# A change to a kernel

A Trainium2 kernel in Tile. Each change is traced through the code before it is run; then its result is given, and at the end why.

## The inputs

From the reference program:

~~~python
D_MODEL = 2048
BATCH = 1
SEQ = 256
DEPTH = 1
MIX_WIDTH = D_MODEL
ATTN_WIDTH = MIX_WIDTH // 2
CONV_WIDTH = MIX_WIDTH - ATTN_WIDTH
DIFF_HEAD_DIM = 64
DIFF_V_DIM = 2 * DIFF_HEAD_DIM
N_DIFF_HEADS = ATTN_WIDTH // DIFF_V_DIM
IN_COLS = 3 * ATTN_WIDTH + 2 * CONV_WIDTH
CONV_KERNEL = 31
D_FF = 5632
ROPE_THETA = 10000.0
Q_BLOCK = 128
RMS_EPS = 1e-6
LN_EPS = 1e-5
FFN_RESIDUAL_WEIGHT = 0.5
N_MOD = 9
POS_OFFSET_MAX = 1024
kernel_name = 'hybrid_diffattn_conformer_macaron_block'
_drawn_inputs = setup_inputs
def setup_inputs(seed: int = 0) -> dict:
    key = jax.random.key(seed)
    ks = jax.random.split(key, 32)
    f32 = jnp.float32
    D, F, L = D_MODEL, D_FF, DEPTH
    def nrm(k, shape, s):
        return jax.random.normal(k, shape, f32) * s
    gate_offset = jnp.repeat(jnp.tile(jnp.array([0.0, 0.0, 1.0], f32), 3), D)
    positions = (jnp.arange(SEQ, dtype=jnp.int32)[None, :]
                 + jax.random.randint(ks[2], (BATCH, 1), 0, POS_OFFSET_MAX, dtype=jnp.int32))
    return {
        'x': nrm(ks[0], (BATCH, SEQ, D), 1.0),
        'c': nrm(ks[1], (BATCH, D), 1.0),
        'positions': positions,
        'w_ada': nrm(ks[3], (L, D, N_MOD * D), 0.1 * D ** -0.5),
        'b_ada': nrm(ks[4], (L, N_MOD * D), 0.02) + gate_offset,
        'ffn1_norm': 1.0 + nrm(ks[5], (L, D), 0.02),
        'ffn1_w_gu': nrm(ks[6], (L, D, 2 * F), D ** -0.5),
        'ffn1_w_down': nrm(ks[7], (L, F, D), F ** -0.5),
        'mix_norm': 1.0 + nrm(ks[8], (L, D), 0.02),
        'w_in': nrm(ks[9], (L, D, IN_COLS), D ** -0.5),
        'q_norm': 1.0 + nrm(ks[10], (L, DIFF_HEAD_DIM), 0.02),
        'k_norm': 1.0 + nrm(ks[11], (L, DIFF_HEAD_DIM), 0.02),
        'lambda_q1': nrm(ks[12], (L, DIFF_HEAD_DIM), 0.1),
        'lambda_k1': nrm(ks[13], (L, DIFF_HEAD_DIM), 0.1),
        'lambda_q2': nrm(ks[14], (L, DIFF_HEAD_DIM), 0.1),
        'lambda_k2': nrm(ks[15], (L, DIFF_HEAD_DIM), 0.1),
        'subln': 1.0 + nrm(ks[16], (L, DIFF_V_DIM), 0.02),
        'conv_w': nrm(ks[17], (L, CONV_KERNEL, CONV_WIDTH), CONV_KERNEL ** -0.5),
        'conv_b': nrm(ks[18], (L, CONV_WIDTH), 0.02),
        'conv_ln_g': 1.0 + nrm(ks[19], (L, CONV_WIDTH), 0.02),
        'conv_ln_b': nrm(ks[20], (L, CONV_WIDTH), 0.02),
        'w_out': nrm(ks[21], (L, MIX_WIDTH, D), MIX_WIDTH ** -0.5),
        'ffn2_norm': 1.0 + nrm(ks[22], (L, D), 0.02),
        'ffn2_w_gu': nrm(ks[23], (L, D, 2 * F), D ** -0.5),
        'ffn2_w_down': nrm(ks[24], (L, F, D), F ** -0.5),
    }
def setup_inputs(seed=0):
    import zlib
    import numpy as np
    out = dict(_drawn_inputs(seed))
    spreads = {}
    factors = {'ffn1_norm': 5.569,
     'mix_norm': 3.45,
     'q_norm': 6.116,
     'k_norm': 6.576,
     'lambda_q2': 200.0,
     'subln': 155.055,
     'conv_b': 14.206,
     'conv_ln_g': 179.092,
     'conv_ln_b': 186.564,
     'ffn2_norm': 29.802,
     'lambda_q1': 3.284}
    for name, (base, spread) in spreads.items():
        noise = np.random.default_rng([zlib.crc32(name.encode()), seed]).standard_normal(out[name].shape)
        drawn = base * np.exp(spread * noise) if base else spread * noise
        out[name] = __import__('jax').numpy.asarray(drawn.astype(out[name].dtype))
    for name, factor in factors.items():
        out[name] = (out[name] * factor).astype(out[name].dtype)
    return out
~~~

## The kernel

This version passes the check below. Parts that the changes do not touch are left out, as marked.

~~~python
from collections import deque
from contextlib import ExitStack
import numpy as np
import concourse.bass as bass
import concourse.tile as tile
from concourse import mybir
from concourse._compat import with_exitstack
F32 = mybir.dt.float32
F32R = mybir.dt.float32r
BF16 = mybir.dt.bfloat16
I32 = mybir.dt.int32
AF = mybir.ActivationFunctionType
ALU = mybir.AluOpType
AX = mybir.AxisListType
P = 128
D = 2048
S = 256
NT = 2
KT = 16
F = 5632
NCH = 22
NFT = 44
# ... lines 23 to 28 stand in the diff
NEG = -1e30
_COLS = {}
def _cols():
    pos = 0
    for name, n in (("bada", 144), ("n1", 16), ("nm", 16), ("n2", 16), ("convw", 8 * CK), ("convb", 8),
                    ("lng", 8), ("lnb", 8), ("subln", 1), ("qn", DH), ("kn", DH), ("lam", 4 * DH),
                    ("inv", 32), ("ident", P), ("mask", P)):
        _COLS[name] = (pos, n)
        pos += n
    return pos
NCOLS = _cols()
@with_exitstack
def block_kernel(ctx: ExitStack, tc: tile.TileContext, x_in, c_in, pos_in, w_ada, small, w_gu1, w_dn1,
                 w_in, w_out, w_gu2, w_dn2, out):
    nc = tc.nc
    const = ctx.enter_context(tc.tile_pool(name="const", bufs=1))
    blkp = ctx.enter_context(tc.tile_pool(name="blkp", bufs=34))
    rawp = ctx.enter_context(tc.tile_pool(name="rawp", bufs=4))
    whp = ctx.enter_context(tc.tile_pool(name="whp", bufs=3))
    wlp = ctx.enter_context(tc.tile_pool(name="wlp", bufs=3))
    tmpp = ctx.enter_context(tc.tile_pool(name="tmpp", bufs=6))
    smp = ctx.enter_context(tc.tile_pool(name="smp", bufs=8))
    accp = ctx.enter_context(tc.tile_pool(name="accp", bufs=6, space=bass.MemoryType.PSUM))
    tpp = ctx.enter_context(tc.tile_pool(name="tpp", bufs=2, space=bass.MemoryType.PSUM))
    uid = [0]
    def nm(s):
        uid[0] += 1
        return f"{s}_{uid[0]}"
    def blk(shape, dtype=F32):
        return blkp.tile(shape, dtype, tag="blk", name=nm("blk"))
    def tmp(shape, dtype=F32):
        return tmpp.tile(shape, dtype, tag="tmp", name=nm("tmp"))
    def sm(shape, tag="sm"):
        return smp.tile(shape, F32, tag=tag, name=nm(tag))
    def acc_tile(shape=(P, 512)):
        return accp.tile(list(shape), F32, tag="acc", name=nm("acc"))
# ... lines 65 to 76 stand in the diff
    ident = col("ident")
    identb = const.tile([P, P], BF16, name="identb")
    nc.vector.tensor_copy(out=identb, in_=ident)
    maskb = const.tile([P, P], BF16, name="maskb")
    nc.vector.tensor_copy(out=maskb, in_=col("mask"))
    half = const.tile([P, 8], F32, name="half")
    nc.gpsimd.memset(half, -0.5)
    def rstd_of(ss, n, count, eps):
        nc.vector.tensor_scalar(out=ss, in0=ss, scalar1=1.0 / count, scalar2=eps, op0=ALU.mult, op1=ALU.add)
        nc.gpsimd.tensor_tensor(out=ss, in0=ss, in1=half[:, :n], op=ALU.pow)
    bg = deque()
    def fill(n):
        while n > 0 and bg:
            bg.popleft()()
            n -= 1
    def drain():
        while bg:
            bg.popleft()()
    ada_cols = {}
    def ada(j):
# ... lines 97 to 99 left out
        raw = rawp.tile([P, D], F32, tag="raw", name=nm("raw"))
        nc.sync.dma_start(out=raw, in_=w_ada[j])
        nc.vector.tensor_tensor_reduce(out=raw, in0=raw, in1=c_bc, scale=1.0, scalar=0.0, op0=ALU.mult,
                                       op1=ALU.add, accum_out=ada_cols[g][:, j % 8:j % 8 + 1])
        if j % 8 == 7:
            p0 = _COLS["bada"][0]
            nc.vector.tensor_add(out=ada_cols[g], in0=ada_cols[g], in1=cst[:, p0 + 8 * g:p0 + 8 * g + 8])
    ada_next = [0]
    credit = [0.0]
    def ada_until(j):
        while ada_next[0] < j:
            ada(ada_next[0])
            ada_next[0] += 1
    def ada_share(r, limit):
        credit[0] += r
        while credit[0] >= 1.0:
            credit[0] -= 1.0
            if ada_next[0] < limit:
                ada(ada_next[0])
                ada_next[0] += 1
    mods = {}
    def modulation(base, kb, norm):
        key = (base, kb)
        if key not in mods:
            a = ada_cols[(base + 8 * kb) // 8].rearrange("p (k two) -> p two k", two=2)
            G = const.tile([P, 4], F32, name=f"G{base}_{kb}")
            nc.vector.scalar_tensor_tensor(out=G, in0=a[:, 0, :], scalar=1.0, in1=col(norm)[:, 4 * kb:4 * kb + 4],
                                           op0=ALU.add, op1=ALU.mult)
            SH = const.tile([P, 4], F32, name=f"SH{base}_{kb}")
            nc.vector.tensor_copy(out=SH, in_=a[:, 1, :])
            mods[key] = (G, SH)
        return mods[key]
    def gate(base, scale):
        res = []
        for pr in range(2):
            b = blk([P, 2, 512])
            for i in range(2):
                n = 2 * pr + i
                tp = tp_tile((P, 4, P))
                for j in range(4):
                    g = base + 4 * n + j
                    nc.tensor.transpose(tp[:, j, :], ada_cols[g // 8][:, g % 8:g % 8 + 1].to_broadcast([P, P]), ident)
# ... lines 142 to 155 stand in the diff
    def mm3(acc, a, w, start, stop):
        ah, al = a
        wh, wl = w
# ... lines 159 to 226 stand in the diff
            tp = tp_tile((P, 2, S))
            for t in range(NT):
                nc.vector.tensor_add(out=p[:, t, :], in0=accs[t], in1=p[:, t, :])
                nc.scalar.activation(out=p[:, t, :256], in_=p[:, t, :256], func=AF.Silu)
                nc.vector.tensor_mul(out=p[:, t, 256:], in0=p[:, t, :256], in1=p[:, t, 256:])
                for i in range(2):
                    nc.tensor.transpose(tp[:, i, t * P:(t + 1) * P], p[:, t, 256 + i * P:256 + (i + 1) * P], ident)
            a = blk([P, 2, 2, S], F32R)
            split_from_psum(tp, a[:, 0], a[:, 1])
            aT[c] = a
        groups = [[0, 1, 2]] + [[c] for c in range(3, NCH)]
        pend = []
# ... lines 239 to 296 stand in the diff
    for t in range(NT):
        nc.vector.tensor_scalar(out=ang[:, t, :], in0=col("inv"), scalar1=pos_f[:, t:t + 1], scalar2=None,
                                op0=ALU.mult)
    trig = tmp([P, 2, NT, 32])
    two_pi = 2.0 * np.pi
    pieces, rest = [], two_pi
    for bits in (5, 13, 21):
        v = float(np.floor(rest * 2.0 ** bits) / 2.0 ** bits)
        pieces.append(v)
        rest -= v
    pieces.append(float(np.float32(rest)))
    magic = 1.5 * 2.0 ** 23
    for i, (quarter, shift) in enumerate(((0.25, np.pi / 2), (0.0, 0.0))):
        kq = tmp([P, NT, 32])
        nc.vector.tensor_scalar(out=kq, in0=ang, scalar1=1.0 / two_pi, scalar2=quarter, op0=ALU.mult, op1=ALU.add)
        nc.vector.tensor_scalar(out=kq, in0=kq, scalar1=magic, scalar2=None, op0=ALU.add)
        nc.vector.tensor_scalar(out=kq, in0=kq, scalar1=-magic, scalar2=None, op0=ALU.add)
        r = trig[:, i]
        src = ang
        for v in pieces:
            nc.vector.scalar_tensor_tensor(out=r, in0=kq, scalar=-v, in1=src, op0=ALU.mult, op1=ALU.add)
            src = r
        if shift:
            nc.vector.tensor_scalar(out=r, in0=r, scalar1=shift, scalar2=None, op0=ALU.add)
# ... lines 321 to 323 left out
    for name, sc in (("qn", 0.125), ("kn", 1.0)):
        g = col(name)
        gc = const.tile([P, NT, DH], F32, name=f"gc_{name}")
        gs = const.tile([P, NT, DH], F32, name=f"gs_{name}")
        for t in range(NT):
            for h2 in range(2):
                o = slice(32 * h2, 32 * h2 + 32)
                r = slice(32 - 32 * h2, 64 - 32 * h2)
                nc.vector.scalar_tensor_tensor(out=gc[:, t, o], in0=trig[:, 0, t, :], scalar=sc, in1=g[:, o],
                                               op0=ALU.mult, op1=ALU.mult)
                nc.vector.scalar_tensor_tensor(out=gs[:, t, o], in0=trig[:, 1, t, :], scalar=sc if h2 else -sc,
                                               in1=g[:, r], op0=ALU.mult, op1=ALU.mult)
        gcs[name] = (gc, gs)
    lam_p = col("lam")
    lsum = const.tile([P, 2], F32, name="lsum")
    for i in range(2):
        lt = tmp([P, DH])
        nc.vector.tensor_tensor_reduce(out=lt, in0=lam_p[:, 2 * i * DH:(2 * i + 1) * DH],
                                       in1=lam_p[:, (2 * i + 1) * DH:(2 * i + 2) * DH], scale=1.0, scalar=0.0,
                                       op0=ALU.mult, op1=ALU.add, accum_out=lsum[:, i:i + 1])
# ... lines 344 to 358 stand in the diff
        ct = 2 * cc + i
        y = ytile[ct // 4][:, ct % 4, :]
        p0 = _COLS["convw"][0] + ct * CK + j
        w = cst[:, p0:p0 + 1]
# ... lines 363 to 369 stand in the diff
        tp = tp_tile((P, 2, S))
        for t in range(NT):
            sg = tmp([P, 256])
            nc.scalar.activation(out=sg, in_=accs[t][:, 256:], func=AF.Sigmoid)
            u = tmp([P, 256])
            nc.vector.tensor_mul(out=u, in0=accs[t][:, :256], in1=sg)
            for i in range(2):
                nc.tensor.transpose(tp[:, i, t * P:(t + 1) * P], u[:, i * P:(i + 1) * P], ident)
        ub = blk([P, 2, S + CK - 1])
        nc.gpsimd.memset(ub[:, :, :CK - 1], 0.0)
        nc.scalar.copy(out=ub[:, :, CK - 1:], in_=tp)
        upad[cc] = ub
# ... lines 382 to 388 stand in the diff
            dst = blk([P, 4, S])
            qT[g] = dst
        else:
            dst = [blk([P, 4, S]) for _ in range(2)]
            nc.gpsimd.memset(dst[0][DH:, :, :], 0.0)
            nc.gpsimd.memset(dst[1][:DH, :, :], 0.0)
            kz[g] = dst
        for t in range(NT):
            a3 = accs[t].rearrange("p (h d) -> p h d", d=DH)
            sq = tmp([P, 8, DH])
            nc.scalar.activation(out=sq, in_=a3, func=AF.Square)
# ... lines 400 to 405 stand in the diff
            for h2 in range(2):
                o = slice(32 * h2, 32 * h2 + 32)
                r = slice(32 - 32 * h2, 64 - 32 * h2)
# ... lines 409 to 415 stand in the diff
                nc.tensor.transpose(tp[:, i, :], Af[:, i * P:(i + 1) * P], ident)
            ts = slice(t * P, (t + 1) * P)
            if name == "q":
                nc.scalar.copy(out=dst[:, :, ts], in_=tp)
            else:
                nc.scalar.copy(out=dst[0][:DH, :, ts], in_=tp[:DH])
                nc.scalar.copy(out=dst[1][DH:, :, ts], in_=tp[DH:])
    def v_chunk(g, accs):
        v = blk([P, NT, 512])
        for t in range(NT):
            nc.scalar.copy(out=v[:, t, :], in_=accs[t])
# ... lines 427 to 433 stand in the diff
            for kb in range(nk):
                o = sc[:, m, kb * P:(kb + 1) * P]
                nc.tensor.matmul(o, qT[g][:, hh_, qb * P:(qb + 1) * P], kz[g][m][:, hh_, kb * P:(kb + 1) * P],
                                 start=True, stop=kb != qb)
                if kb == qb:
# ... lines 439 to 460 stand in the diff
        for kb in range(nk):
            nc.tensor.matmul(av[:, hh_, :], aTs[:, kb, :], vv[g][:, kb, hh_ * P:(hh_ + 1) * P],
                             start=kb == 0, stop=kb == nk - 1)
        if hh_ == 3:
            sq = tmp([P, 4, P])
            nc.scalar.activation(out=sq, in_=av, func=AF.Square)
            rs = sm([P, 4], "rs4")
            nc.vector.tensor_reduce(out=rs, in_=sq, axis=AX.X, op=ALU.add)
            rstd_of(rs, 4, 2 * DH, RMS_EPS)
            on = tmp([P, 4, P])
            nc.vector.tensor_mul(out=on, in0=av, in1=rs.unsqueeze(2).to_broadcast([P, 4, P]))
            tp2 = tp_tile((P, 4, P))
            for i in range(4):
                nc.tensor.transpose(tp2[:, i, :], on[:, i, :], ident)
            if mh[g] is None:
                mh[g], ml[g] = blk([P, 4, S], F32R), blk([P, 4, S], F32R)
            ts = slice(qb * P, (qb + 1) * P)
            hi = mh[g][:, :, ts]
            nc.scalar.activation(out=hi, in_=tp2, func=AF.Identity, scale=sl)
# ... lines 480 to 490 stand in the diff
        for b in range(2):
            nc.vector.tensor_sub(out=ytile[b], in0=ytile[b], in1=mean.unsqueeze(1).to_broadcast([P, 4, S]))
# ... lines 493 to 504 stand in the diff
            for i in range(4):
                nc.scalar.activation(out=ytile[b][:, i, :], in_=ytile[b][:, i, :], func=AF.Silu,
                                     scale=cst[:, g0 + i:g0 + i + 1], bias=cst[:, b0 + i:b0 + i + 1])
# ... lines 508 to 586 stand in the diff
    g = {k: np.asarray(v) for k, v in inputs.items()}
    def cols(v, n):
        return v.reshape(n, P).T
    order = []
    for sh, sc, gt in ((0, 1, 2), (3, 4, 5), (6, 7, 8)):
        for k in range(KT):
            order += [(sc, k), (sh, k)]
        order += [(gt, k) for k in range(KT)]
    rows = [m * KT + k for m, k in order]
    w_ada = g["w_ada"][0].T.reshape(144, P, D)[rows]
    b_ada = g["b_ada"][0].reshape(144, P)[rows].T
    def rep(v):
        return np.broadcast_to(v.reshape(1, -1), (P, v.size))
    inv = (10000.0 ** (-np.arange(0, DH, 2, dtype=np.float64) / DH)).astype(np.float32)
    mask = np.where(np.arange(P)[None, :] <= np.arange(P)[:, None], 0.0, NEG).astype(np.float32)
    conv_w = g["conv_w"][0].T.reshape(8, P, CK).transpose(1, 0, 2).reshape(P, 8 * CK)
    parts = {
        "bada": b_ada, "n1": cols(g["ffn1_norm"][0], 16), "nm": cols(g["mix_norm"][0], 16),
        "n2": cols(g["ffn2_norm"][0], 16), "convw": conv_w, "convb": cols(g["conv_b"][0], 8),
        "lng": cols(g["conv_ln_g"][0], 8), "lnb": cols(g["conv_ln_b"][0], 8), "subln": cols(g["subln"][0], 1),
        "qn": rep(g["q_norm"][0]), "kn": rep(g["k_norm"][0]),
        "lam": rep(np.concatenate([g["lambda_q1"][0], g["lambda_k1"][0], g["lambda_q2"][0], g["lambda_k2"][0]])),
        "inv": rep(inv), "ident": np.eye(P, dtype=np.float32), "mask": mask,
    }
    small = np.concatenate([parts[n] for n in _COLS], axis=1)
    def tiles(w, cols_list):
        k = w.shape[0]
        w4 = w.reshape(k // 512, 4, P, -1)
        res = np.empty((len(cols_list), k // 512, P, 4, 512), w.dtype)
        for i, cl in enumerate(cols_list):
            o = 0
            for a, b in cl:
                res[i, :, :, :, o:o + b - a] = w4[..., a:b].transpose(0, 2, 1, 3)
                o += b - a
        return res.reshape(len(cols_list), k // 512, P, 2048)
# ... lines 622 to 631 stand in the diff
        "w_gu2": tiles(g["ffn2_w_gu"][0], gu), "w_dn2": tiles(g["ffn2_w_down"][0], dn),
    }
def kernel(**inputs):
    import concourse.bacc as bacc
    from concourse.bass_utils import run_bass_kernel_spmd
    nc = bacc.Bacc("TRN2", target_bir_lowering=False, num_devices=1, dynamic_dma_scratch_size=1024)
    arrays, args = {}, []
    for name, a in _layout(inputs).items():
        arrays[f"in_{name}_dram"] = a
        args.append(nc.dram_tensor(f"in_{name}_dram", a.shape, mybir.dt.from_np(a.dtype), kind="ExternalInput").ap())
    o = nc.dram_tensor("out_0_dram", (S, D), F32, kind="ExternalOutput").ap()
    with tile.TileContext(nc) as tc:
        block_kernel(tc, *args, o)
    r = run_bass_kernel_spmd(nc, [arrays], core_ids=[0])
    return r.results[0]["out_0_dram"].reshape(1, S, D)
~~~

## The check

Each version is built for the chip and then run in the instruction-level simulator with its race detector on. The run must end, and the outputs must be finite and agree with the reference within bounds. A version can fail by a data race, a semaphore race, a deadlock, NaN or inf, wrong values, a read of memory that it has not written, or a refusal by the build. The simulator fills memory that was never written with NaN and refuses most reads of bytes that still belong to an earlier tile. Tile gives a tile its slot at its first write; tiles of one tag take their slots in the order in which the code first writes them, while other ready work may be reordered; a deadlock over slots is found when the kernel is built.

## Change 1, to the kernel above

~~~diff
--- before.py
+++ after.py
@@ -23,6 +23,7 @@
 H = 8
 DH = 64
 CK = 31
+TAPS = 7
 RMS_EPS = 1e-6
 LN_EPS = 1e-5
 LAM_INIT = 0.8 - 0.6 * float(np.exp(-0.3 * 0))
@@ -65,12 +66,20 @@
     def tp_tile(shape=(P, 512)):
         return tpp.tile(list(shape), F32, tag="tp", name=nm("tp"))
     c_bc = const.tile([P, D], F32, name="c_bc")
-    nc.sync.dma_start(out=c_bc, in_=c_in.partition_broadcast(P))
+    c_row = [blk([1, 1024]) for _ in range(2)]
+    ones_r = tmp([1, P])
+    nc.gpsimd.memset(ones_r, 1.0)
+    for i in range(2):
+        nc.sync.dma_start(out=c_row[i], in_=c_in[:, i * 1024:(i + 1) * 1024])
+        for j in range(2):
+            pc = acc_tile()
+            nc.tensor.matmul(pc, ones_r, c_row[i][:, j * 512:(j + 1) * 512], start=True, stop=True)
+            o = (2 * i + j) * 512
+            nc.scalar.activation(out=c_bc[:, o:o + 512], in_=pc, func=AF.Silu)
     cst = const.tile([P, NCOLS], F32, name="cst")
     nc.scalar.dma_start(out=cst, in_=small)
     pos_i = const.tile([P, NT], I32, name="pos_i")
     nc.scalar.dma_start(out=pos_i, in_=pos_in)
-    nc.scalar.activation(out=c_bc, in_=c_bc, func=AF.Silu)
     def col(name):
         p0, n = _COLS[name]
         return cst[:, p0:p0 + n]
@@ -142,14 +151,14 @@
                 nc.scalar.mul(out=b[:, i, :], in_=tp.rearrange("p a b -> p (a b)"), mul=scale)
                 res.append(b[:, i, :])
         return res
-    def w_tile(src):
+    def w_tile(src, held=False):
         raw = rawp.tile([P, 4, 512], F32, tag="raw", name=nm("raw"))
         nc.sync.dma_start(out=raw, in_=src.rearrange("p (k n) -> p k n", k=4))
         parts = []
         for h in range(2):
-            hi = whp.tile([P, 2, 512], F32R, tag="whi", name=nm("whi"))
+            hi = blk([P, 2, 512], F32R) if held else whp.tile([P, 2, 512], F32R, tag="whi", name=nm("whi"))
             nc.scalar.copy(out=hi, in_=raw[:, 2 * h:2 * h + 2, :])
-            lo = wlp.tile([P, 2, 512], F32R, tag="wlo", name=nm("wlo"))
+            lo = blk([P, 2, 512], F32R) if held else wlp.tile([P, 2, 512], F32R, tag="wlo", name=nm("wlo"))
             nc.vector.tensor_sub(out=lo, in0=raw[:, 2 * h:2 * h + 2, :], in1=hi.bitcast(F32))
             parts.append((hi, lo))
         return lambda j: (parts[j // 2][0][:, j % 2, :], parts[j // 2][1][:, j % 2, :])
@@ -159,68 +168,90 @@
         nc.tensor.matmul(acc, ah, wh, start=start, stop=False)
         nc.tensor.matmul(acc, ah, wl, start=False, stop=False)
         nc.tensor.matmul(acc, al, wh, start=False, stop=stop)
-    def mm_tile(accs, w, act, k0, start, stop, tmajor=False):
-        order = [(t, j) for t in range(NT) for j in range(4)] if tmajor else \
-                [(t, j) for j in range(4) for t in range(NT)]
-        for t, j in order:
-            mm3(accs[t], act(k0 + j, t), w(j), start and j == 0, stop and j == 3)
+    def mm_tile(accs, w, act, k0, start, stop, ts=(0, 1)):
+        for j in range(4):
+            for t in ts:
+                mm3(accs[t], act(k0 + j, t), w(j), start and j == 0, stop and j == 3)
     def split_from_psum(tp, hi, lo):
         nc.scalar.copy(out=hi, in_=tp)
         nc.vector.tensor_sub(out=lo, in0=tp, in1=hi.bitcast(F32))
     x = []
-    ss = sm([P, NT, 4], "ss")
     def square_sum(n, t, dst):
         q = tmp([P, 512])
         nc.scalar.activation(out=q, in_=x[n][:, t, :], func=AF.Square, accum_out=dst[:, t, n:n + 1])
-    def norm_begin(ss_):
-        rs = []
-        for t in range(NT):
+    class Norm:
+        def __init__(self, base, norm, ss_):
+            self.base, self.norm, self.ss = base, norm, ss_
+            self.r = [None] * NT
+            self.hh, self.hl = [None] * 4, [None] * 4
+            self.done = set()
+        def rstd(self, t):
             r = sm([P, 1], "rstd")
-            nc.vector.tensor_reduce(out=r, in_=ss_[:, t, :], axis=AX.X, op=ALU.add)
+            nc.vector.tensor_reduce(out=r, in_=self.ss[:, t, :], axis=AX.X, op=ALU.add)
             rstd_of(r, 1, D, RMS_EPS)
-            rs.append(r)
-        hh = [blk([P, 4, S], F32R) for _ in range(4)]
-        hl = [blk([P, 4, S], F32R) for _ in range(4)]
-        return rs, hh, hl
-    def norm_piece(st, kb, base, norm, ts=(0, 1)):
-        rs, hh, hl = st
-        G, SH = modulation(base, kb, norm)
-        for t in ts:
+            self.r[t] = r
+        def piece(self, kb, t, fine=False):
+            if (kb, t) in self.done:
+                return
+            self.done.add((kb, t))
+            if self.r[t] is None:
+                self.rstd(t)
+            if self.hh[kb] is None:
+                self.hh[kb], self.hl[kb] = blk([P, 4, S], F32R), blk([P, 4, S], F32R)
+            G, SH = modulation(self.base, kb, self.norm)
             xn = tmp([P, 512])
-            nc.vector.tensor_scalar(out=xn, in0=x[kb][:, t, :], scalar1=rs[t], scalar2=None, op0=ALU.mult)
+            if fine:
+                nc.vector.tensor_scalar(out=xn, in0=x[kb][:, t, :], scalar1=self.r[t], scalar2=None, op0=ALU.mult)
+            else:
+                nc.scalar.activation(out=xn, in_=x[kb][:, t, :], func=AF.Identity, scale=self.r[t])
             tp = tp_tile((P, 4, P))
             for j in range(4):
                 nc.tensor.transpose(tp[:, j, :], xn[:, j * P:(j + 1) * P], ident)
             hf = tmp([P, 4, P])
+            hi = self.hh[kb][:, :, t * P:(t + 1) * P]
+            lo = self.hl[kb][:, :, t * P:(t + 1) * P]
             for j in range(4):
-                nc.vector.tensor_scalar(out=hf[:, j, :], in0=tp[:, j, :], scalar1=G[:, j:j + 1],
-                                        scalar2=SH[:, j:j + 1], op0=ALU.mult, op1=ALU.add)
-            hi = hh[kb][:, :, t * P:(t + 1) * P]
-            nc.scalar.copy(out=hi, in_=hf)
-            nc.vector.tensor_sub(out=hl[kb][:, :, t * P:(t + 1) * P], in0=hf, in1=hi.bitcast(F32))
-    def h_act(st):
-        _, hh, hl = st
-        return lambda k, t: (hh[k // 4][:, k % 4, t * P:(t + 1) * P], hl[k // 4][:, k % 4, t * P:(t + 1) * P])
-    def ffn(st, base, norm, w_gu, w_dn, gate_base, ada_a, ada_b, last):
-        nonlocal ss
-        act = h_act(st)
-        parts = []
-        for c in range(NCH):
+                if fine or j < 2:
+                    nc.vector.tensor_scalar(out=hf[:, j, :], in0=tp[:, j, :], scalar1=G[:, j:j + 1],
+                                            scalar2=SH[:, j:j + 1], op0=ALU.mult, op1=ALU.add)
+                else:
+                    nc.scalar.activation(out=hf[:, j, :], in_=tp[:, j, :], func=AF.Identity, scale=G[:, j:j + 1],
+                                         bias=SH[:, j:j + 1])
+                if fine:
+                    nc.scalar.copy(out=hi[:, j, :], in_=hf[:, j, :])
+                    nc.vector.tensor_sub(out=lo[:, j, :], in0=hf[:, j, :], in1=hi[:, j, :].bitcast(F32))
+            if not fine:
+                nc.scalar.copy(out=hi, in_=hf)
+                nc.vector.tensor_sub(out=lo, in0=hf, in1=hi.bitcast(F32))
+        def act(self, k, t):
+            sl_ = (slice(None), k % 4, slice(t * P, (t + 1) * P))
+            return self.hh[k // 4][sl_], self.hl[k // 4][sl_]
+    HOLD = 3
+    def ffn(st, w_gu, w_dn, gate_base, ada_a, ada_b, nxt):
+        base = st.base
+        act = st.act
+        parts = [None] * NCH
+        def stage_a(c, w, accs, ts):
+            mm_tile(accs, w, act, 0, True, True, ts)
+            if parts[c] is None:
+                parts[c] = blk([P, NT, 512])
+            for t in ts:
+                nc.scalar.copy(out=parts[c][:, t, :], in_=accs[t])
+        def pieces():
+            for kb in range(1, 4):
+                if ada_next[0] >= base + 8 * kb + 8:
+                    for t in range(NT):
+                        st.piece(kb, t)
+        first = [(c, w_tile(w_gu[c, 0], True), [acc_tile() for _ in range(NT)]) for c in range(HOLD)]
+        for t in range(NT):
+            for c, w, accs in first:
+                stage_a(c, w, accs, (t,))
+        ada_share(ada_a[0] * HOLD, ada_a[1])
+        for c in range(HOLD, NCH):
             w = w_tile(w_gu[c, 0])
-            accs = [acc_tile() for _ in range(NT)]
-            mm_tile(accs, w, act, 0, True, True)
-            p = blk([P, NT, 512])
-            nc.scalar.copy(out=p[:, 0, :], in_=accs[0])
-            nc.scalar.copy(out=p[:, 1, :], in_=accs[1])
-            parts.append(p)
+            stage_a(c, w, [acc_tile() for _ in range(NT)], (0, 1))
             ada_share(ada_a[0], ada_a[1])
-            for kb in range(1, 4):
-                if (base, kb) not in mods and ada_next[0] >= base + 8 * kb + 8:
-                    norm_piece(st, kb, base, norm)
-        ada_until(base + 32)
-        for kb in range(1, 4):
-            if (base, kb) not in mods:
-                norm_piece(st, kb, base, norm)
+            pieces()
         aT = [None] * NCH
         def finish(c, accs):
             p = parts[c]
@@ -239,58 +270,75 @@
         for g in groups:
             accs = {c: [acc_tile() for _ in range(NT)] for c in g}
             for pc in range(1, 4):
+                ada_until(base + 8 * pc + 8)
+                pieces()
                 for c in g:
                     w = w_tile(w_gu[c, pc])
                     mm_tile(accs[c], w, act, 4 * pc, pc == 1, pc == 3)
-                    ada_share(ada_b[0], ada_b[1])
+                    if len(g) > 1:
+                        ada_share(ada_a[0], ada_a[1])
+                        pieces()
+                    else:
+                        ada_share(ada_b[0], ada_b[1])
                     if pc == 1:
                         while pend:
                             finish(*pend.pop(0))
             for c in g:
                 pend.append((c, accs[c]))
-        last_pend = pend
         def a_act(k, t):
             a = aT[k // 2]
             return a[:, 0, k % 2, t * P:(t + 1) * P], a[:, 1, k % 2, t * P:(t + 1) * P]
-        nss = sm([P, NT, 4], "ss")
         gbc = None
-        def evac(n, accs):
-            for t in range(NT):
+        def evac(n, accs, ts=(0, 1)):
+            for t in ts:
                 m = tmp([P, 512])
                 nc.vector.tensor_mul(out=m, in0=accs[t], in1=gbc[n])
                 nc.vector.tensor_add(out=x[n][:, t, :], in0=x[n][:, t, :], in1=m)
-                if last:
+                if nxt is None:
                     nc.sync.dma_start(out=out[t * P:(t + 1) * P, n * 512:(n + 1) * 512], in_=x[n][:, t, :])
                 else:
-                    square_sum(n, t, nss)
+                    square_sum(n, t, nxt.ss)
         prev = None
         for n in range(4):
             accs = [acc_tile() for _ in range(NT)]
+            held = []
             for pc in range(11):
-                w = w_tile(w_dn[n, pc])
-                mm_tile(accs, w, a_act, 4 * pc, pc == 0, pc == 10, tmajor=(n == 3 and pc == 10))
+                hold = n == 3 and pc >= 11 - HOLD
+                w = w_tile(w_dn[n, pc], hold)
                 ada_share(ada_b[0], ada_b[1])
+                if hold:
+                    held.append((pc, w))
+                    continue
+                mm_tile(accs, w, a_act, 4 * pc, pc == 0, pc == 10)
                 if pc == 0:
-                    while last_pend:
-                        finish(*last_pend.pop(0))
+                    while pend:
+                        finish(*pend.pop(0))
                     if prev is not None:
                         evac(*prev)
                         prev = None
                 if n == 0 and pc == 2:
                     ada_until(gate_base + 16)
                     gbc = gate(gate_base, 0.5)
+            if held:
+                if nxt is not None:
+                    ada_until(nxt.base + 8)
+                for t in range(NT):
+                    for pc, w in held:
+                        mm_tile(accs, w, a_act, 4 * pc, pc == 0, pc == 10, (t,))
+                    evac(n, accs, (t,))
+                    if nxt is not None:
+                        nxt.piece(0, t, True)
             prev = (n, accs)
-        evac(*prev)
-        ss = nss
-    ada_until(2)
+    norm1 = Norm(0, "n1", sm([P, NT, 4], "ss"))
+    norm_m = Norm(48, "nm", sm([P, NT, 4], "ss"))
+    norm2 = Norm(96, "n2", sm([P, NT, 4], "ss"))
     for n in range(4):
         b = blk([P, NT, 512])
         nc.sync.dma_start(out=b, in_=x_in[:, n * 512:(n + 1) * 512].rearrange("(t p) n -> p t n", p=P))
         x.append(b)
+        for t in range(NT):
+            square_sum(n, t, norm1.ss)
     ada_until(8)
-    for n in range(4):
-        for t in range(NT):
-            square_sum(n, t, ss)
     pos_f = const.tile([P, NT], F32, name="pos_f")
     nc.vector.tensor_copy(out=pos_f, in_=pos_i)
     ang = const.tile([P, NT, 32], F32, name="ang")
@@ -344,15 +392,11 @@
     nlam = const.tile([P, 1], F32, name="nlam")
     sl = const.tile([P, 1], F32, name="sl")
     nc.vector.tensor_scalar(out=sl, in0=col("subln"), scalar1=1.0 - LAM_INIT, scalar2=None, op0=ALU.mult)
-    st = norm_begin(ss)
-    norm_piece(st, 0, 0, "n1")
-    ffn(st, 0, "n1", w_gu1, w_dn1, 32, (0.78, 32), (0.5, 96), False)
-    ada_until(96)
-    st = norm_begin(ss)
-    for kb in range(4):
-        norm_piece(st, kb, 48, "nm", (0,))
-        norm_piece(st, kb, 48, "nm", (1,))
-    act = h_act(st)
+    for t in range(NT):
+        norm1.piece(0, t, True)
+    ffn(norm1, w_gu1, w_dn1, 32, (0.78, 32), (0.72, 104), norm_m)
+    st = norm_m
+    act = st.act
     upad = [None] * 4
     ytile = [blk([P, 4, S]) for _ in range(2)]
     def conv_tap(cc, i, j):
@@ -363,7 +407,7 @@
         u = upad[cc][:, i, j:j + S]
         if j == 0:
             b0 = _COLS["convb"][0] + ct
-            nc.vector.tensor_scalar(out=y, in0=u, scalar1=w, scalar2=cst[:, b0:b0 + 1], op0=ALU.mult, op1=ALU.add)
+            nc.scalar.activation(out=y, in_=u, func=AF.Identity, scale=w, bias=cst[:, b0:b0 + 1])
         else:
             nc.vector.scalar_tensor_tensor(out=y, in0=u, scalar=w, in1=y, op0=ALU.mult, op1=ALU.add)
     def conv_chunk(cc, accs):
@@ -382,7 +426,7 @@
         for j in range(CK):
             for i in range(2):
                 bg.append(lambda i=i, j=j: conv_tap(cc, i, j))
-    qT, kz, vv = {}, {}, {}
+    qT, kz, vv, rq_of = {}, {}, {}, {}
     def qk_chunk(name, g, accs):
         gc, gs = gcs["qn" if name == "q" else "kn"]
         if name == "q":
@@ -400,6 +444,8 @@
             rs = sm([P, 8], "rs8")
             nc.vector.tensor_reduce(out=rs, in_=sq, axis=AX.X, op=ALU.add)
             rstd_of(rs, 8, DH, RMS_EPS)
+            if name == "q":
+                rq_of[g, t] = rs
             A = tmp([P, 8, DH])
             nc.vector.tensor_mul(out=A, in0=a3, in1=gc[:, t, :].unsqueeze(1).to_broadcast([P, 8, DH]))
             B = tmp([P, 8, DH])
@@ -409,7 +455,8 @@
                 nc.vector.tensor_mul(out=B[:, :, o], in0=a3[:, :, r],
                                      in1=gs[:, t, o].unsqueeze(1).to_broadcast([P, 8, 32]))
             nc.vector.tensor_add(out=A, in0=A, in1=B)
-            nc.vector.tensor_mul(out=A, in0=A, in1=rs.unsqueeze(2).to_broadcast([P, 8, DH]))
+            if name == "k":
+                nc.vector.tensor_mul(out=A, in0=A, in1=rs.unsqueeze(2).to_broadcast([P, 8, DH]))
             tp = tp_tile((P, 4, P))
             Af = A.rearrange("p h d -> p (h d)")
             for i in range(4):
@@ -427,7 +474,8 @@
         vv[g] = v
     mh, ml = [None] * 4, [None] * 4
     avs = {}
-    def attn_unit(g, qb, hh_):
+    aTs_of = {}
+    def attn_probs(g, qb, hh_):
         nk = qb + 1
         sc = acc_tile((P, 2, S))
         for m in range(2):
@@ -439,22 +487,27 @@
                     nc.tensor.matmul(o, identb, maskb, start=False, stop=True)
         nmax = sm([P, 2], "nmax")
         nc.vector.tensor_reduce(out=nmax, in_=sc[:, :, :nk * P], axis=AX.X, op=ALU.max, negate=True)
+        rq = rq_of[g, qb][:, 2 * hh_:2 * hh_ + 2]
+        nc.vector.tensor_mul(out=nmax, in0=nmax, in1=rq)
         pr = tmp([P, 2, S])
         sums = sm([P, 2], "sums")
         for m in range(2):
             nc.scalar.activation(out=pr[:, m, :nk * P], in_=sc[:, m, :nk * P], func=AF.Exp, bias=nmax[:, m:m + 1],
-                                 scale=1.0, accum_out=sums[:, m:m + 1])
+                                 scale=rq[:, m:m + 1], accum_out=sums[:, m:m + 1])
         nc.vector.reciprocal(out=sums, in_=sums)
         nc.vector.tensor_mul(out=sums[:, 1:2], in0=sums[:, 1:2], in1=nlam)
-        nc.vector.tensor_scalar(out=pr[:, 1, :nk * P], in0=pr[:, 1, :nk * P], scalar1=sums[:, 1:2], scalar2=None,
-                                op0=ALU.mult)
+        nc.scalar.activation(out=pr[:, 1, :nk * P], in_=pr[:, 1, :nk * P], func=AF.Identity, scale=sums[:, 1:2])
         nc.vector.scalar_tensor_tensor(out=pr[:, 0, :nk * P], in0=pr[:, 0, :nk * P], scalar=sums[:, 0:1],
                                        in1=pr[:, 1, :nk * P], op0=ALU.mult, op1=ALU.add)
         tp = tp_tile((P, 2, P))
         for kb in range(nk):
             nc.tensor.transpose(tp[:, kb, :], pr[:, 0, kb * P:(kb + 1) * P], ident)
-        aTs = tmp([P, 2, P])
-        nc.scalar.copy(out=aTs[:, :nk, :], in_=tp[:, :nk, :])
+        if hh_ == 0:
+            aTs_of[g, qb] = blk([P, 4, 2, P])
+        nc.scalar.copy(out=aTs_of[g, qb][:, hh_, :nk, :], in_=tp[:, :nk, :])
+    def attn_av(g, qb, hh_):
+        nk = qb + 1
+        aTs = aTs_of[g, qb][:, hh_]
         if hh_ == 0:
             avs[(g, qb)] = acc_tile((P, 4, P))
         av = avs[(g, qb)]
@@ -480,11 +533,9 @@
             nc.vector.scalar_tensor_tensor(out=ml[g][:, :, ts], in0=tp2, scalar=sl, in1=hi.bitcast(F32),
                                            op0=ALU.mult, op1=ALU.subtract)
     def conv_ln():
-        mean = acc_tile((P, S))
+        mean = tp_tile((P, S))
         ones = tmp([P, P])
         nc.gpsimd.memset(ones, 1.0 / 1024.0)
-        hs = tmp([P, S])
-        nc.gpsimd.memset(hs, -0.5)
         for ct in range(8):
             nc.tensor.matmul(mean, ones, ytile[ct // 4][:, ct % 4, :], start=ct == 0, stop=ct == 7)
         sqs = []
@@ -493,12 +544,17 @@
             q = blk([P, 4, S])
             nc.scalar.activation(out=q, in_=ytile[b], func=AF.Square)
             sqs.append(q)
-        var = acc_tile((P, S))
-        for ct in range(8):
-            nc.tensor.matmul(var, ones, sqs[ct // 4][:, ct % 4, :], start=ct == 0, stop=ct == 7)
-        rs = tmp([P, S])
-        nc.vector.tensor_scalar(out=rs, in0=var, scalar1=LN_EPS, scalar2=None, op0=ALU.add)
-        nc.gpsimd.tensor_tensor(out=rs, in0=rs, in1=hs, op=ALU.pow)
+        var = tp_tile((P, NT))
+        for t in range(NT):
+            for ct in range(8):
+                nc.tensor.matmul(var[:, t:t + 1], sqs[ct // 4][:, ct % 4, t * P:(t + 1) * P], ones[:, :1],
+                                 start=ct == 0, stop=ct == 7)
+        rv = sm([P, NT], "rv")
+        nc.vector.tensor_scalar(out=rv, in0=var, scalar1=LN_EPS, scalar2=None, op0=ALU.add)
+        nc.gpsimd.tensor_tensor(out=rv, in0=rv, in1=half[:, :NT], op=ALU.pow)
+        rs = tp_tile((P, S))
+        for t in range(NT):
+            nc.tensor.transpose(rs[:, t * P:(t + 1) * P], rv[:, t:t + 1].to_broadcast([P, P]), ident)
         for b in range(2):
             nc.vector.tensor_mul(out=ytile[b], in0=ytile[b], in1=rs.unsqueeze(1).to_broadcast([P, 4, S]))
             g0, b0 = _COLS["lng"][0] + 4 * b, _COLS["lnb"][0] + 4 * b
@@ -508,79 +564,95 @@
             mh[2 + b], ml[2 + b] = blk([P, 4, S], F32R), blk([P, 4, S], F32R)
             nc.scalar.copy(out=mh[2 + b], in_=ytile[b])
             nc.vector.tensor_sub(out=ml[2 + b], in0=ytile[b], in1=mh[2 + b].bitcast(F32))
-    pend = []
+    kinds = [("q", 0), ("k", 0), ("q", 1), ("k", 1), ("v", 0), ("v", 1)]
+    probs, avq = deque(), deque()
     def finish_mix(ci, accs):
         if ci < 4:
             conv_chunk(ci, accs)
+            return
+        kind, g = kinds[ci - 4]
+        if kind == "v":
+            v_chunk(g, accs)
+            avq.extend((g, qb, h_) for qb in range(2) for h_ in range(4))
         else:
-            kind, g = "qkv"[(ci - 4) % 3], (ci - 4) // 3
-            if kind == "v":
-                v_chunk(g, accs)
+            qk_chunk(kind, g, accs)
+            if kind == "k":
+                if g == 0:
+                    nc.scalar.activation(out=lsum, in_=lsum, func=AF.Exp)
+                    nc.vector.tensor_sub(out=nlam, in0=lsum[:, 1:2], in1=lsum[:, 0:1])
+                    nc.vector.tensor_scalar(out=nlam, in0=nlam, scalar1=-LAM_INIT, scalar2=None, op0=ALU.add)
+                probs.extend((g, qb, h_) for qb in range(2) for h_ in range(4))
+    pend = []
+    for ci in range(10):
+        accs = [acc_tile() for _ in range(NT)]
+        held = []
+        for pc in range(4):
+            hold = ci == 0 and pc < HOLD
+            for t in range(NT):
+                st.piece(pc, t) if not hold else None
+            w = w_tile(w_in[ci, pc], hold)
+            if hold:
+                held.append((pc, w))
+                if pc < HOLD - 1:
+                    continue
+                for t in range(NT):
+                    for p_, w_ in held:
+                        st.piece(p_, t)
+                        mm_tile(accs, w_, act, 4 * p_, p_ == 0, p_ == 3, (t,))
             else:
-                qk_chunk(kind, g, accs)
-    units = deque()
-    def lam_now():
-        nc.scalar.activation(out=lsum, in_=lsum, func=AF.Exp)
-        nc.vector.tensor_sub(out=nlam, in0=lsum[:, 1:2], in1=lsum[:, 0:1])
-        nc.vector.tensor_scalar(out=nlam, in0=nlam, scalar1=-LAM_INIT, scalar2=None, op0=ALU.add)
-    for g in [[0, 1], [2], [3]] + [[c] for c in range(4, 10)]:
-        accs = {c: [acc_tile() for _ in range(NT)] for c in g}
-        for pc in range(4):
-            for c in g:
-                w = w_tile(w_in[c, pc])
-                mm_tile(accs[c], w, act, 4 * pc, pc == 0, pc == 3)
-                if pc == 0:
-                    while pend:
-                        finish_mix(*pend.pop(0))
-                    if c == 7:
-                        lam_now()
-                        for qb in range(2):
-                            for hh_ in range(4):
-                                units.append((0, qb, hh_))
-                fill(6)
-                if units:
-                    attn_unit(*units.popleft())
-        for c in g:
-            pend.append((c, accs[c]))
-    while units:
-        attn_unit(*units.popleft())
+                mm_tile(accs, w, act, 4 * pc, pc == 0, pc == 3)
+            if pc == 0:
+                while pend:
+                    finish_mix(*pend.pop(0))
+            fill(TAPS)
+            if probs:
+                attn_probs(*probs.popleft())
+            if avq:
+                attn_av(*avq.popleft())
+        pend.append((ci, accs))
+    gbc = gate(80, 1.0)
     while pend:
         finish_mix(*pend.pop(0))
-    drain()
-    conv_ln()
-    for qb in range(2):
-        for hh_ in range(4):
-            attn_unit(1, qb, hh_)
-    gbc = gate(80, 1.0)
+    while probs:
+        attn_probs(*probs.popleft())
+    while avq:
+        attn_av(*avq.popleft())
     def m_act(k, t):
         return mh[k // 4][:, k % 4, t * P:(t + 1) * P], ml[k // 4][:, k % 4, t * P:(t + 1) * P]
-    nss = sm([P, NT, 4], "ss")
-    def evac_out(n, accs):
-        for t in range(NT):
+    def evac_out(n, accs, ts=(0, 1)):
+        for t in ts:
             m = tmp([P, 512])
             nc.vector.tensor_mul(out=m, in0=accs[t], in1=gbc[n])
             nc.vector.tensor_add(out=x[n][:, t, :], in0=x[n][:, t, :], in1=m)
-            square_sum(n, t, nss)
-    prev = []
-    for g in ([0, 1], [2], [3]):
-        accs = {n: [acc_tile() for _ in range(NT)] for n in g}
-        order = (0, 2, 3, 1)
-        for i, pc in enumerate(order):
-            for n in g:
-                w = w_tile(w_out[n, pc])
-                mm_tile(accs[n], w, m_act, 4 * pc, i == 0, i == 3, tmajor=(n == 3 and i == 3))
-                if i == 0:
-                    while prev:
-                        evac_out(*prev.pop(0))
-        for n in g:
-            prev.append((n, accs[n]))
-    while prev:
-        evac_out(*prev.pop(0))
-    ss = nss
+            square_sum(n, t, norm2.ss)
     ada_until(104)
-    st = norm_begin(ss)
-    norm_piece(st, 0, 96, "n2")
-    ffn(st, 96, "n2", w_gu2, w_dn2, 128, (0.78, 128), (0.5, 144), True)
+    accs = {}
+    for pc in range(4):
+        if pc == 2:
+            drain()
+            conv_ln()
+        for n in range(3):
+            if pc == 0:
+                accs[n] = [acc_tile() for _ in range(NT)]
+            w = w_tile(w_out[n, pc])
+            mm_tile(accs[n], w, m_act, 4 * pc, pc == 0, pc == 3)
+            fill(TAPS)
+    last = [acc_tile() for _ in range(NT)]
+    held = []
+    for pc in range(4):
+        w = w_tile(w_out[3, pc], pc > 0)
+        if pc == 0:
+            mm_tile(last, w, m_act, 0, True, False)
+            for n in range(3):
+                evac_out(n, accs[n])
+        else:
+            held.append((pc, w))
+    for t in range(NT):
+        for pc, w in held:
+            mm_tile(last, w, m_act, 4 * pc, False, pc == 3, (t,))
+        evac_out(3, last, (t,))
+        norm2.piece(0, t, True)
+    ffn(norm2, w_gu2, w_dn2, 128, (0.78, 128), (0.5, 144), None)
 def _f(a):
     return np.ascontiguousarray(a)
 def _layout(inputs):
@@ -622,10 +694,10 @@
     gu = [[(256 * c, 256 * c + 256), (F + 256 * c, F + 256 * c + 256)] for c in range(NCH)]
     dn = [[(512 * n, 512 * n + 512)] for n in range(4)]
     wi = [[(3072 + 256 * c, 3328 + 256 * c), (4096 + 256 * c, 4352 + 256 * c)] for c in range(4)]
-    for hg in range(2):
-        wi += [[(1024 * m + 512 * hg, 1024 * m + 512 * hg + 512)] for m in range(3)]
+    for m, hg in ((0, 0), (1, 0), (0, 1), (1, 1), (2, 0), (2, 1)):
+        wi.append([(1024 * m + 512 * hg, 1024 * m + 512 * hg + 512)])
     return {
-        "x": _f(g["x"][0]), "c": _f(g["c"][0]), "positions": _f(g["positions"][0].reshape(NT, P).T),
+        "x": _f(g["x"][0]), "c": _f(g["c"]), "positions": _f(g["positions"][0].reshape(NT, P).T),
         "w_ada": _f(w_ada), "small": _f(small),
         "w_gu1": tiles(g["ffn1_w_gu"][0], gu), "w_dn1": tiles(g["ffn1_w_down"][0], dn),
         "w_in": tiles(g["w_in"][0], wi), "w_out": tiles(g["w_out"][0], dn),
~~~

### Trace

1. The diff, in order.
- c_in: `c_row` (two [1,1024] tiles, tag blk), `ones_r` (tag tmp), four matmuls into tag acc, Silu into `c_bc`.
- `w_tile(held)`: four blk tiles instead of whi/wlo. `mm_tile` takes `ts`.
- `Norm`: holds ss, rstd and hh/hl (blk), with work moved to ScalarE.
- `ffn`: three chunks or pieces held, token-major; `ada_until` calls moved; the next norm starts inside the down phase.
- conv tap 0 goes to ScalarE; `rq_of` keeps the q rs8 tiles.
- attention is split into `attn_probs` and `attn_av`, through `aTs_of` (blk).
- `conv_ln`: mean, var and rs in tag tp, new tag rv.
- mix loop, w_out loop and layout order of `w_in`; `c` is now (1,2048).

2. Prologue. `ones_r` is memset whole before use, and `c_row[i]` is filled by DMA from `c_in[:, i*1024:...]`, which fits the (1,2048) layout. K=1, M=128, N=512 fp32 fills one bank, and o = 0, 512, 1024, 1536 covers all of `c_bc`. The first `ada` reads it later.

3. SBUF bytes per partition. blk 34×4096 = 139264, raw 32768, whi and wlo 12288 each, tmp 12288: 208896. Const: c_bc 8192, cst 1137×4 padded 4576, pos_i/pos_f/half 96, bf16 pair 512, ang 256, gc/gs 2048, lsum/nlam/sl 96, G/SH 768, and 18 ada columns 576 if they are [P,8] in const (their allocation is left out): 17120. Seven small tags at 8×32: 1792, of which rv is 256 new. Total 227808. The Trainium skill gives 224 KiB active on trn2, 229376; less the kernel's 1024 of scratch, 228352. It fits, with a few hundred bytes to spare.

4. Does stage A overflow blk? Start: x 4, hh/hl[0] 2, held 12, parts 3. The held ones are last read in `first`, so they can go before later parts are needed. Peak: x 4 + hh/hl 8 + parts 22 = 34 exactly. In `finish`, `a` is first written by `split_from_psum`, after the transposes that read `p` last; the part's slot serves `a`. No later instruction is needed for the release.

5. Down phase: x 4 + aT 22 + gate 2 = 28 once hh/hl are done. At n=3, held weights need 12, hence 40 on paper. However aT[0..15] are last read by pc 0 to 7 of n=3, written before the held matmuls and needing none of the held tiles. Then x 4, gate 2, aT 6, held 12, next hh/hl 2 = 26. The mix's own 12 held tiles may wait for these matmuls, which come earlier. No cycle.

6. PSUM acc, six slots. `first` takes six, all released by the copies. Group [0,1,2] keeps six while c=3 needs two, written before `finish` in the code. The adds in `finish(0)` need only completed matmuls and no slot of tag acc, so they can run while the new matmul waits. In w_out, `last` stands the same way before `evac_out(0)`: its readers need finished accs, gbc and tmp. In the mix at ci=9: current 2, pending 2, sc 1, av 1, six; sc leaves within its unit.

7. Is every ada column there, now that `ada_until(96)` is gone? Before ffn1, 8. Stage A and the triple group call 2.34 + 28×0.78 = 24.18, giving 32. Next 57 + 44 shares at 0.72 = 72.72, with 0.18 carried 72.90: 72 more, ada_next 104. norm_m needs at most 80, gate(80) needs 96. In ffn1's group, pc=1,2,3 force 16, 24, 32 before `pieces()`, so hh[pc] exists before `mm_tile` at k0=4*pc. ffn2 starts at 104 and ends stage A and the triple at 128; its gate forces 144. This suspicion ends with numbers in hand.

8. Norm ordering. `nxt.piece(0, t)` follows `evac(3, accs, (t,))`; n=0..2 were evacuated at pc 0 of the following n, so ss[:,t,0:4] is complete before `rstd(t)`. `done` stops repeats. In the mix, ci=0 calls kb 0..2 in the held loop and kb 3 at pc=3. Start is true only for p_=0 and stop only at pc 3, per t in its own bank.

9. Split attention. `rs` is kept for q: q0, k0, q1, k1 times two t make eight rs8 tiles, bufs 8, so none is reused. Columns 128*hh_ hold heads 2hh_ and 2hh_+1; kz[0] and kz[1] select them; `rq[:, 2*hh_:...]` matches, rows being the tokens of qb. Row scaling commutes with the rope and the product; rq is positive, so the maximum scales too, and -1e30 times rq stays finite and gives exp 0. For qb=0 only kb 0 of aTs is written and only kb 0 read.

10. Order of the mix. `kinds` and layout agree: (m,hg) = q0,k0,q1,k1,v0,v1. `nlam` is computed at k0, before any probs are taken. Probs of g0 run in ci 6 and 7, and av of g0 starts in ci 9. Blk at ci=9: x 4, hh/hl 8, ytile 2, last upad 1, q/k of g1 3, aTs 4, v 1 = 23, then mh/ml. After it, gate 2 and v1 fit easily.

11. Convolution. From ci=1, 36 fills of 7 are 252 against 248 taps, and `drain()` precedes `conv_ln`. w_out pc 0 and 1 read mh[0], mh[1], both written by the drained av loop; pc 2 and 3 follow `conv_ln`. Tap 0 on ScalarE writes y, and the next tap on VectorE reads it, a tracked dependency.

12. `conv_ln`. var[:, t] = sqs.T @ ones[:, :1] gives the per-token variance. The column groups share a bank and `start` clears its bits, but group t=0 is finished before t=1 starts, and the Trainium skill says clearing removes bits, not data. rv is in SBUF for the GpSimd pow. The broadcast transpose puts rv[p] in column p of every row. Three tp tiles over two slots: mean is released by the subtractions before rs. The final multiply has one PSUM input, as the skill allows.

13. ScalarE and VectorE both read one tp bank in `piece`. The skill says colliding reads raise an error; Tile orders two engines on one bank of a tensor, which closes it.

14. Forecast: nothing is unclosed. The riskiest access is the held weights against 34 blk slots, closed by aT[0..15] ending at pc 7. The thin SBUF margin is the remaining doubt. A pass is expected.

Verdict before the run: it passes the check (chance of passing: 84 in 100).

### Result

The version passed the check.

## Why change 1 passed

A near version deadlocked:

~~~text
DeadlockException: Deadlock detected!
Tile acc_1488_8391 (needed by I-8394, InstMatmult from kernel.py::540) is waiting for a slot of tag 'acc' of pool 'accp' (bufs=6); all of that tag's slots are held by acc_1452_8181, acc_1453_8182, acc_1459_8217, acc_1460_8218, acc_1466_8253, acc_1467_8254.
Tile whi_1507_8489 (needed by I-8490, InstTensorCopy from kernel.py::160) is waiting for a slot of tag 'whi' of pool 'whp' (bufs=3); all of that tag's slots are held by whi_1500_8451, whi_1502_8455, whi_1505_8485.
[cut]
~~~

From that version to this one (the hunks that bear on the fault; 5 others are left out):

~~~diff
--- before.py
+++ after.py
@@ -534,5 +534,5 @@
                                            op0=ALU.mult, op1=ALU.subtract)
     def conv_ln():
-        mean = acc_tile((P, S))
+        mean = tp_tile((P, S))
         ones = tmp([P, P])
         nc.gpsimd.memset(ones, 1.0 / 1024.0)
@@ -545,5 +545,5 @@
             nc.scalar.activation(out=q, in_=ytile[b], func=AF.Square)
             sqs.append(q)
-        var = acc_tile((P, NT))
+        var = tp_tile((P, NT))
         for t in range(NT):
             for ct in range(8):
~~~

The easiest place to break is `conv_ln()`, called at `if pc == 2:` inside the w_out loop. At `pc == 0`, `accs[n] = [acc_tile() for _ in range(NT)]` runs for n = 0, 1, 2: six tiles, the whole of `accp` (bufs=6). They are read only by `evac_out(n, accs[n])`, after `pc == 3`. The matmuls of `pc` 2 and 3 read `mh[2]`, `mh[3]` and their `ml`, which `conv_ln` writes. A seventh acc tile inside `conv_ln` therefore waits for tiles that cannot finish without it.

The near version has `mean = acc_tile((P, S))` and `var = acc_tile((P, NT))`. Its message shows that state: acc_1488 wanted by I-8394, an InstMatmult, with six acc tiles holding every slot. Counting the printed lines puts that instruction on the `mean` matmul. The whi wait is likely a consequence: the converted weights sit behind the blocked matmuls.

Here `mean = tp_tile((P, S))` and `var = tp_tile((P, NT))` draw on `tpp` (bufs=2). `rs` is the third; the subtractions free `mean` before `rs` is written. The deciding rule, no slot until a holder's readers have run, comes from the slot rules and the message.

The trace in hindsight. The forecast was right. Step 12 came nearest: it placed mean, var and rs in tag tp and showed two slots suffice. Step 6 counted acc for the mix and `last`, but never the six accumulators open across `conv_ln`, so the reason for tp went unsaid, and step 14 named the blk slots as riskiest instead. Recounts agree: 227808 bytes with a few hundred spare, 34 blk at step 4's peak, 40 falling to 26 at the held matmuls, ada_next 104, 252 fills against 248 taps. Step 3's ada column size rested on left-out lines. The pass settles the space and blk-slot doubts for the build only; the bank-sharing of steps 12 and 13 on a chip is not run.

To carry over. When work that takes a PSUM slot moves between the matmuls of an open accumulation, count that tag's open tiles at the call: if they fill the pool and wait on that work's output, it cannot take a slot of that tag there; another tag is one cure.
